# A change to a kernel

A Trainium2 kernel in Tile. Each change is traced through the code before it is run; then its result is given, and at the end why.

## The inputs

From the reference program:

~~~python
D_MODEL = 2048
BATCH = 1
SEQ = 256
DEPTH = 1
PLE_DIM = 256
R_HEADS = 16
R_HEAD = 64
R_WIDTH = R_HEADS * R_HEAD
DECAY_LORA = 64
AAA_LORA = 64
GATE_LORA = 160
R_GN_EPS = 64e-5
RWKV_COLS = 3 * R_WIDTH + DECAY_LORA + AAA_LORA + GATE_LORA
M_HEADS = 8
M_QK = 64
M_V = 128
M_WIDTH = M_HEADS * M_V
CONV_K = 4
CHUNK = 128
M_NORM_EPS = 1e-6
MLSTM_COLS = 2 * M_HEADS * M_QK + 2 * M_WIDTH + 2 * M_HEADS
GATE_COLS = 2 * D_MODEL
IN_COLS = RWKV_COLS + MLSTM_COLS + GATE_COLS
N_GROUPS = 4
EXPERTS_PER_GROUP = 8
N_EXPERTS = N_GROUPS * EXPERTS_PER_GROUP
TOP_K = 2
D_EXPERT = 512
MOE_BLOCK = 128
LN_EPS = 1e-5
ALPHA = (2 * DEPTH) ** 0.25
BETA = (8 * DEPTH) ** -0.25
kernel_name = 'hybrid_rwkv7_mlstm_hmoe_block'
F32 = jnp.float32
~~~

The reference program's inputs, by name, type and shape:

~~~text
x: float32 [1, 256, 2048]
p: float32 [1, 1, 256, 256]
w_in: float32 [1, 2048, 10544]
mu_shift: float32 [1, 3360]
w0: float32 [1, 1024]
w_w2: float32 [1, 64, 1024]
a0: float32 [1, 1024]
w_a2: float32 [1, 64, 1024]
w_g2: float32 [1, 160, 1024]
k_k: float32 [1, 1024]
k_a: float32 [1, 1024]
r_k: float32 [1, 16, 64]
lnx_w: float32 [1, 1024]
lnx_b: float32 [1, 1024]
conv_w: float32 [1, 4, 1024]
conv_b: float32 [1, 1024]
i_bias: float32 [1, 8]
f_bias: float32 [1, 8]
mh_w: float32 [1, 1024]
b_gate: float32 [1, 4096]
w_br: float32 [1, 1024, 2048]
w_bm: float32 [1, 1024, 2048]
w_out: float32 [1, 2048, 2048]
ln1_w: float32 [1, 2048]
ln1_b: float32 [1, 2048]
w_rg: float32 [1, 2048, 4]
b_rg: float32 [1, 4]
w_re: float32 [1, 2048, 32]
b_re: float32 [1, 32]
w_gate: float32 [1, 32, 2048, 512]
w_up: float32 [1, 32, 2048, 512]
w_down: float32 [1, 32, 512, 2048]
w_pg: float32 [1, 2048, 2048]
w_ple: float32 [1, 256, 2048]
ln2_w: float32 [1, 2048]
ln2_b: float32 [1, 2048]
~~~

## The kernel

This version passes the check below. Parts that the changes do not touch are left out, as marked.

~~~python
import math
from collections import deque
from contextlib import ExitStack, nullcontext
import numpy as np
import concourse.bass as bass
import concourse.tile as tile
from concourse import mybir
from concourse._compat import with_exitstack
FT = mybir.dt.float32
FR = mybir.dt.float32r
I32 = mybir.dt.int32
AF = mybir.ActivationFunctionType
OP = mybir.AluOpType
# ... lines 14 to 16 left out
T = 256
# ... lines 18 to 30 left out
for _name, _w in (("ident", 128), ("tris", 128), ("tri", 128), ("blk", 128), ("ones", 128),
                  ("io32", 32), ("eye32", 32), ("eye64", 64), ("nm1", 64), ("lv", 320), ("room", 64),
                  ("row4", 2), ("tile", 1), ("m64", 128)):
# ... lines 34 to 41 left out
def _constants():
# ... lines 43 to 47 left out
    put("ident", p == j)
# ... lines 49 to 56 left out
    put("m64", np.concatenate([i < k, i <= k], 1))
    put("lv", np.concatenate([((i // b) % 2 == 1) & (k // b == i // b - 1) for b in (2, 4, 8, 16, 32)], 1))
# ... lines 59 to 70 left out
        30, 31]
N_32, N_64, N_96 = 17, 9, 7
NPG = 206
AHEAD = 4
SPARE = 16
# ... lines 76 to 83 stand in the diff
    if len(dims) > 1:
        names = "abcde"[:len(dims)]
        ap = ap.rearrange("p (%s) -> p %s" % (" ".join(names), " ".join(names)),
                          **{m: d for m, d in zip(names, dims)})
    return ap
@with_exitstack
def hybrid_block(ctx: ExitStack, tc: tile.TileContext, xt, xp, vec, cst, sel8, rows, ln1c, pt, w_lora, w_rkv, w_qk,
                 w_mv, w_o, w_gt, lw, lg1, w_br, w_bm, w_out, ifb, w_rt, b_rt, w_gu0, w_gu2, w_dn, w_pg, out):
    nc = tc.nc
    pe, act, dve, pool, sp = nc.tensor, nc.scalar, nc.vector, nc.gpsimd, nc.sync
    mm = pe.matmul
    sb = ctx.enter_context(tc.tile_pool(name="sb", bufs=1))
    ps = ctx.enter_context(tc.tile_pool(name="ps", bufs=1, space=bass.MemoryType.PSUM))
# ... lines 97 to 99 left out
    def bank():
        return ps.tile([128, 512], FT, name="mps", tag="m", bufs=4)
    def big(i, dt=FT):
        return sb.tile([128, 4096], dt, name=f"B{i}", tag=f"B{i}")
    B = [big(i, FR if i in (2, 7, 8, 9) else FT) for i in range(12)]
# ... lines 105 to 109 left out
    def passing(dt=FT):
        return sb.tile([128, 1280], dt, name="R", tag="R")
    R0 = passing()
    def cst_(name, w=None, o=0):
        return C[:, _CST[name] + o:_CST[name] + o + (w or 128)]
# ... lines 115 to 121 stand in the diff
    wh = [_carve(B[7], 512 * i, 512) for i in range(4)]
    wl = [_carve(B[7], 2048 + 512 * i, 512) for i in range(4)]
    xraw = _carve(B[3], 0, 16, 256)
    eps_r = sm[:, 0:1]
    eps_m = sm[:, 1:2]
# ... lines 127 to 140 left out
    def unit(kind, srcs, nk, ncol, mv, evac):
        u = len(units)
        units.append((kind, nk, ncol, mv, evac))
        n = 2 if kind == "T" else 1
        for k in range(0, nk, 2 * n):
            loads.append((ncol, srcs[:, k:k + 2 * n, :]))
            subs.extend([(u, k, len(loads) - 1), (u, k + n, len(loads) - 1)])
    def issue(n):
        while state["dma"] < min(n, len(loads)):
# ... lines 150 to 156 left out
    def split(n):
        while state["split"] < min(n, len(subs)):
            i = state["split"]
            u, k, d = subs[i]
            w = units[u][2] * (2 if units[u][0] == "T" else 1)
            second = i > 0 and subs[i - 1][2] == d
            src, h = wraw[d % 4][:, second * w:second * w + w], wh[i % 4][:, :w]
            act.activation(h, src, AF.Copy)
            dve.tensor_tensor(wl[i % 4][:, :w], src, h.bitcast(FT), op=OP.subtract)
# ... lines 166 to 168 left out
    mixers, evacs, later = [], [], []
    clock = {"wait": 0}
    def empty(n=1, every=False):
        while n and evacs:
            try:
                next(evacs[0])
# ... lines 175 to 178 left out
    def advance():
        empty()
        if not mixers:
            return
        if clock["wait"] > 0:
            clock["wait"] -= 1
            return
        while mixers:
            try:
                n = next(mixers[0])
            except StopIteration:
                mixers.pop(0)
                continue
            if n:
                clock["wait"] = n - 1
                return
    def drain():
        empty(100, True)
        while mixers:
            try:
                next(mixers[0])
            except StopIteration:
                mixers.pop(0)
    def run(hi):
        i = state["sub"]
        while i < len(subs) and subs[i][0] < hi:
            u, k, _ = subs[i]
# ... lines 206 to 211 left out
            pt_ = state["ps"]
            h, l = wh[i % 4], wl[i % 4]
            while mv is of_y and free["y"] < k // 2:
                advance()
            first, last = k == 0, k + (2 if kind == "T" else 1) == nk
            if kind == "T":
                for k in (k, k + 1):
                    x, o = mv(k), (k % 2) * ncol
                    for c in range(ncol // 128):
                        w = slice(o + c * 128, o + c * 128 + 128)
                        mm(pt_[:, c], h[:, w], x.rearrange("p a t -> p (a t)"), start=k == 0, stop=False)
                        mm(pt_[:, c, :256], l[:, w], x[:, 0], start=False, stop=k == nk - 1)
            else:
                x = mv(k)
                mh, ml = x[:, 0], x[:, 1]
                def block(tb, mh=mh, ml=ml, h=h, l=l, first=first, last=last, o=pt_):
                    o, ts_ = o[:, tb, :], slice(tb * 128, tb * 128 + 128)
# ... lines 229 to 232 left out
                if u == len(units) - 1 and k >= 12:
                    later.append(block)
                else:
                    block(1)
            if last and later:
                empty(100, True)
                close(pt_, later)
            elif last:
                empty(100, True)
                evacs.append(evac(pt_))
# ... lines 243 to 245 left out
    F0, F1, K0, K1, K2 = B[0], B[1], B[3], B[4], B[5]
    zr = _carve(F0, 0, 2, 256)
    zk = _carve(F0, 512, 2, 256)
    zv = _carve(F0, 1024, 2, 4, 2, 64)
    aa = _carve(F0, 2048, 2, 256)
    kp = _carve(F0, 2560, 2, 256)
    ss = _carve(F0, 3072, 2, 256)
    kk_ = _carve(F0, 3584, 2, 256)
    cs = _carve(F1, 0, 8, 65)
    e1 = _carve(F1, 520, 8, 65)
# ... lines 256 to 286 stand in the diff
        act.activation(dst, p_[:, :n, 256:], AF.Copy)
        dve.tensor_tensor(dst, dst, p_[:, :n, :256], op=OP.add)
        return dst
    def total_slow(p_, dst=None):
        dst = tmp[0] if dst is None else dst
        n = dst.shape[1]
        act.activation(dst, p_[:, :n, 256:], AF.Copy)
        yield
        dve.tensor_tensor(dst, dst, p_[:, :n, :256], op=OP.add)
        yield
        return dst
    def shift_mix(dst, src, mu, omu):
        act.activation(dst, src, AF.Identity, bias=0.0, scale=omu)
        dve.scalar_tensor_tensor(dst[:, 1:], src[:, :255], mu, dst[:, 1:], op0=OP.mult, op1=OP.add)
    def shift_chunks(dst, src, mu, omu):
        s = src.rearrange("p (j n) -> p j n", n=64)
        act.activation(dst, s, AF.Identity, bias=0.0, scale=omu)
# ... lines 304 to 307 left out
    def evac_lora(u):
        def f(p_):
            if u == 0:
                t = total(p_)
# ... lines 312 to 315 left out
            total(p_, igfg[:, None, :])
# ... lines 317 to 319 left out
            for z in (zg0, zg1):
                act.activation(z, z, AF.Tanh, scale=0.5)
                dve.tensor_scalar(z, z, 0.5, 0.5, op0=OP.mult, op1=OP.add)
        return f
    def evac_mixed(g, w):
        name, lock, old = (("mu_r", "zr", g - 1), ("mu_k", "zr", g - 1), ("mu_v", "zv", g - 2))[w]
        dst = (zr, zk, zv[:, g % 2])[w]
        def f(p_):
            t = yield from total_slow(p_)
            while free[lock] < old:
                yield
            for c in range(2):
                (shift_chunks if w == 2 else shift_mix)(dst[:, :, c] if w == 2 else dst[:, c], t[:, c],
# ... lines 333 to 342 stand in the diff
        yield Y_PRO[0]
        pw, pa, *pg = (bank() for _ in range(4))
        for c in range(2):
            mm(pg[c][:, :256], lwt[:, 256 + c * 128:384 + c * 128], zg0, start=True, stop=False)
        for c in range(2):
            o, w = slice(c * 256, c * 256 + 256), slice(c * 128, c * 128 + 128)
            mm(pw[:, o], lwt[:64, w], zl[:64], start=True, stop=True)
            mm(pa[:, o], lwt[64:, w], zl[64:], start=True, stop=True)
        for c in range(2):
            n = slice(64 * c, 64 * c + 64)
            mm(pg[c][:, :256], lg1t[n], zg1[n], start=False, stop=True)
        for c in range(2):
            act.activation(cs[:, 4 * c:4 * c + 4, 1:], pw[:, c * 256:c * 256 + 256].rearrange(
                "p (t n) -> p t n", t=4), AF.Tanh, scale=0.5, bias=v_("w0", 2 * g + c))
        yield Y_PRO[1]
        pn = bank()
        mm(pn, cst_("blk"), ss.rearrange("p c t -> p (c t)"), start=True, stop=True)
        if g < 3:
            pool.dma_start(lwt, lw[g + 1])
            pool.dma_start(lg1t, lg1[g + 1])
        for c in range(2):
# ... lines 364 to 370 stand in the diff
        dve.tensor_copy(mid, cs[:, :, 32:33])
        yield Y_PRO[3]
        act.activation(ss.rearrange("p c t -> p (c t)"), pn, AF.Sqrt)
        dve.tensor_tensor(cs, cs, mid.to_broadcast([128, 8, 65]), op=OP.subtract)
        yield Y_PRO[4]
        act.activation(e1, cs, AF.Exp, scale=-0.5 * CDEC)
        dve.tensor_scalar(ss, ss, 1e-12, None, op0=OP.max)
        yield Y_PRO[5]
        act.activation(cs, cs, AF.Exp, scale=0.5 * CDEC)
# ... lines 380 to 382 left out
        for c in range(2):
            act.activation(kp[:, c], aa[:, c], AF.Identity, bias=V1[:, 27 + 2 * g + c:28 + 2 * g + c],
                           scale=v_("k_a", 2 * g + c))
# ... lines 386 to 399 left out
        for c in range(2):
            dve.scalar_tensor_tensor(Q[:, :, c], s3(aa)[:, c], 0.5, c3(cs[:, :, 1:])[:, c], op0=OP.mult, op1=OP.mult)
        yield Y_PRO[12]
        dve.tensor_tensor(by(PR[:, :, 0]), s3(kk_), c3(e1[:, :, :64]), op=OP.mult)
        yield Y_PRO[13]
        dve.tensor_tensor(by(PR[:, :, 1]), s3(zr), c3(e1[:, :, 1:]), op=OP.mult)
        yield Y_PRO[14]
        for c in range(2):
            dve.scalar_tensor_tensor(zr[:, c], zr[:, c], v_("r_k", 2 * g + c), kp[:, c], op0=OP.mult,
                                     op1=OP.mult)
        e1c = e1.rearrange("p (c s) n -> p c s n", s=4)
# ... lines 411 to 419 stand in the diff
        act.activation(vN.rearrange("p j n -> p (j n)"), pv, AF.Copy)
        for w, a in ((0, Q), (1, Kp)):
            pq = bank()
            for j in range(3):
                pe.transpose(pq[:, j * 128:j * 128 + 128], tok(a, j), ident)
            act.activation(QK[:, w].rearrange("p j n -> p (j n)"), pq[:, :384], AF.Copy)
        pb = bank()
        mm(pb, cst_("blk"), zr.rearrange("p c t -> p (c t)"), start=True, stop=True)
# ... lines 428 to 584 stand in the diff
        yT = ysq.rearrange("p s h n -> p (s h n)").rearrange("p (c t) -> p c t", c=2)
        pyc = py.rearrange("p (j c n) -> p c j n", j=4, c=2)
        for c, q in quads:
# ... lines 588 to 603 stand in the diff
    sgq = _carve(F0, 3072, 4, 256)
    vm_ = _carve(F1, 0, 2, 8, 129)
    igfg = _carve(R0, 512, 256)
    lif = sm[:, 8:40].rearrange("p (s w h) -> p s w h", s=2, w=2)
    acol = sm[:, 40:56].rearrange("p (s h) -> p s h", s=2)
# ... lines 609 to 614 left out
    grow = _carve(K1, 0, 256)
    onesr = _carve(K1, 256, 256)
    Mrow = _carve(K1, 512, 256)
    sel = _carve(K1, 768, 8, 128)
    gpad = _carve(K2, 2560, 2, 128)
    ew = [_carve(K1, 1792, 384), _carve(K1, 2176, 384)]
    hmean = _carve(K1, 2560, 2, 8)
    hrstd = _carve(K1, 2576, 2, 8)
    yTm = _carve(K1, 2592, 2, 256)
    hN = _carve(K2, 0, 2, 8, 128)
    hmv = _carve(K2, 2048, 2, 8, 2)
    hst = _carve(K2, 2080, 6)
    def evac_qk(u):
        w = u // 2
# ... lines 629 to 635 stand in the diff
                d = dst[:, i % 4]
                act.activation(d, src, AF.Identity, scale=v_("cw3", i), bias=v_("conv_b", i))
                for j in range(1, 4):
                    if j == 2:
                        yield
# ... lines 641 to 644 left out
            if u % 2:
                yield
                act.activation(sgq, dst, AF.Tanh, scale=0.5)
                yield
                dve.scalar_tensor_tensor(dst, sgq, 1.0, dst, op0=OP.add, op1=OP.mult)
# ... lines 650 to 656 stand in the diff
                               AF.Copy)
                yield
            if w == 0:
                pool.memset(vm_[:, :, :, 128:129], 1.0)
            else:
                mixers.append(mlstm())
# ... lines 663 to 668 stand in the diff
            dve.tensor_scalar(t, t, 0.5, 0.5, op0=OP.mult, op1=OP.add)
            free["o"] = u
        return f
    def mlstm():
        y8 = big(3, FR)
        ym.append(_carve(y8, 0, 8, 2, 256))
# ... lines 675 to 678 left out
        for tb in range(2):
            pe.transpose(pc[:, tb * 128:tb * 128 + 128], igfg[:, tb * 128:tb * 128 + 128], ident)
        for tb in range(2):
# ... lines 682 to 685 left out
        act.activation(lt1, lt1, AF.Exp, scale=-1.0)
        dve.tensor_scalar(lt2, lt1, 1.0, None, op0=OP.add)
        dve.tensor_scalar(acol, lt2, -1.0, None, op0=OP.add)
        dve.tensor_tensor(lt1, lt1, acol, op=OP.subtract)
# ... lines 690 to 692 left out
        dve.tensor_tensor(lt1, lt1, lt2, op=OP.subtract)
        yield 4
        pa = bank()
        mm(pa[:, :8], cst_("tri"), lt1[:, 0], start=True, stop=True)
        mm(pa[:, 8:16], cst_("ones"), lt1[:, 0], start=True, stop=False)
        mm(pa[:, 8:16], cst_("tri"), lt1[:, 1], start=False, stop=True)
        dve.tensor_copy(acol.rearrange("p s h -> p (s h)"), pa[:, :16])
        dve.tensor_tensor(gcol, lif[:, :, 0, :], acol, op=OP.subtract)
# ... lines 701 to 703 left out
        pg = bank()
        for tb in range(2):
            pe.transpose(pg[:, tb * 128:tb * 128 + 128], gpad[:, tb], ident)
        dve.tensor_copy(grow, pg[:, :256])
        dve.tensor_tensor_scan(Mrow, onesr, grow, -3.0e38, op0=OP.mult, op1=OP.max)
        yield 1
        pm = bank()
        for tb in range(2):
            pe.transpose(pm[:, tb * 8:tb * 8 + 8], Mrow[:8, tb * 128:tb * 128 + 128], ident[:8, :8])
        dve.tensor_tensor(mcol.rearrange("p s h -> p (s h)"), pm[:, :16],
                          acol.rearrange("p s h -> p (s h)"), op=OP.add)
        act.activation(mcol, mcol, AF.Exp, scale=-1.0)
# ... lines 716 to 718 left out
        def scores(h):
            c, n, o = h // 2, *(slice(64 * i, 64 * i + 64) for i in (h % 2, 1 - h % 2))
# ... lines 721 to 731 left out
        def finish(h):
            e = ew[h % 2]
            ed = e.rearrange("p (a b) -> p a b", b=128)
            dve.tensor_tensor(ed[:, ::2, :], ed[:, ::2, :], cst_("tri")[:, None, :].to_broadcast([128, 2, 128]),
# ... lines 736 to 747 left out
        def copy_out(h):
            pn2 = pair(h)
            del held[h]
            for tb in range(2):
                act.activation(hN[:, tb, h, :], pn2[:, tb, :128], AF.Copy, scale=den[:, tb:tb + 1])
# ... lines 753 to 774 left out
        while free["o"] < 3:
            yield 1
        for h2 in range(5):
# ... lines 778 to 786 left out
            py = bank()
# ... lines 788 to 799 left out
    def evac_gate(u):
        def f(p_):
            t = yield from total_slow(p_, gates[u // 8][:, 2 * u % 16:2 * u % 16 + 2])
            for c in range(2):
                act.activation(t[:, c], t[:, c], AF.Tanh, scale=0.5, bias=v_("b_gate", 2 * u + c))
                yield
        return f
# ... lines 807 to 848 left out
        for tb in range(2):
# ... lines 850 to 852 left out
    def close(p_, blocks):
# ... lines 854 to 871 left out
        add_rows(3, 1, p_)
# ... lines 873 to 876 left out
    def evac_out(u):
        def f(p_):
            x1, = xa
            if u == 0:
                held.extend(bank() for _ in range(4))
            for tb in range(2):
                add_rows(u, tb, p_)
# ... lines 884 to 887 left out
            for half in range(2):
                pz, k0 = held[1 + (2 * u + half) % 3], 4 * u + 2 * half
                for tb in range(2):
                    for j in range(2):
                        pe.transpose(pz[:, j * 256 + tb * 128:j * 256 + tb * 128 + 128],
                                     x1[:, tb, (k0 + j) * 128:(k0 + j) * 128 + 128], ident)
                act.activation(fl(xrT[:, k0 % 8:k0 % 8 + 2]), pz, AF.Copy)
# ... lines 895 to 907 left out
    for e in (*range(NE - 2), NE - 1):
        seq += [("gu", e, q) for q in QS]
        seq += [("pg", PG_AT.index(e), 0)] if e in PG_AT else []
        seq += [("dn", e, 0), ("dn", e, 1)]
    parts = ("gu", 0, 3)
    seq.remove(parts)
    homes = [(B[11], 2048, 2048), (C, _CST["eye64"], 512), (C, _CST["tri"], 256), (B[11], 512, 512)]
# ... lines 915 to 927 left out
    idle, at = deque((9, 0, 1, 2, 3, 10, 6, 5, 7, 4)), {}
    sp_count = {}
    def load(key, n, x=None, q_=None):
        kind, e, q = key
        w, sp = place(n), q_ or nc.sync
        of = lambda a, i: a[e, i] if x is None else a[bass.ds(x, 1), i].rearrange("o p f -> (o p) f")
        if kind == "pg":
# ... lines 935 to 941 left out
    def fetch(n=99):
        n = min(n, len(idle), len(seq) - len(at))
        while n:
            keys, e = [], seq[len(at)][1]
            kind = seq[len(at)][0]
            cond = kind != "pg" and e > 1
# ... lines 948 to 950 left out
            while n and len(at) < len(seq) and (seq[len(at)][0] == "pg") == (kind == "pg") and seq[len(at)][1] == e:
                key = seq[len(at)]
                at[key] = idle.popleft()
                keys.append(key)
# ... lines 955 to 971 left out
    def release(*keys):
        idle.extend(at[key] for key in keys)
    of_ym = lambda k: ym[0][:, k]
    def u_mixed(g, *ws):
        for w in ws:
# ... lines 977 to 997 stand in the diff
        unit("N", w_mv[w], 16, 512, of_x, evac_mv(w))
    for u in range(4):
        unit("T", w_o[u], 16, 256, of_x, evac_o(u))
    n_in = len(units)
    for u in range(8):
        unit("T", w_br[u], 8, 256, of_y, evac_br(u))
    n_br = len(units)
    for u in range(8):
        unit("T", w_bm[u], 8, 256, of_ym, evac_bm(u))
# ... lines 1007 to 1009 left out
    for u in range(4):
        unit("N", w_out[u], 16, 512, of_mix, evac_out(u))
# ... lines 1012 to 1021 left out
    sp.dma_start(m64, cst[:, NCST - 128:])
    pool.dma_start(lwt, lw[0])
    pool.dma_start(lg1t, lg1[0])
    pool.dma_start(ifbt.rearrange("p w h -> p (w h)"), ifb.to_broadcast([128, 16]))
# ... lines 1026 to 1030 left out
        dve.tensor_scalar(V1[:, 27:], V[:, _VEC["k_a"]:_VEC["k_a"] + 8], -1.0, 1.0, op0=OP.mult, op1=OP.add)
    def part_x(q):
        s, d = slice(4 * q, 4 * q + 4), xm[q // 2][:, 4 * (q % 2):4 * (q % 2) + 4]
        act.activation(d[:, :, 0], xraw[:, s], AF.Copy)
        dve.tensor_tensor(d[:, :, 1], xraw[:, s], d[:, :, 0].bitcast(FT), op=OP.subtract)
    part_x(0)
# ... lines 1037 to 1043 stand in the diff
    rw = passing()
    wrt = _carve(rw, 0, 16, 36)
    brt = _carve(rw, 576, 36)
    ptT = _carve(M, 256, 2, 256)
    sp.dma_start(wrt, w_rt)
    sp.dma_start(ptT, pt)
    sp.dma_start(brt, b_rt.to_broadcast([128, 36]))
# ... lines 1051 to 1054 left out
    def fold(w, dst, sum_):
        dve.tensor_tensor(dst, wrt, lnc[:, w, :, None].to_broadcast([128, 16, 36]), op=OP.mult)
        dve.tensor_reduce(sum_, dst.rearrange("p k c -> p c k"), axis=AX.X, op=OP.add)
    def fold_sums():
        pz = bank()
        mm(pz[:, :36], cst_("ones"), wsum, start=True, stop=True)
        mm(pz[:, 64:100], cst_("ones"), bsum, start=True, stop=True)
        dve.tensor_copy(wsum, pz[:, :36])
        dve.tensor_tensor(brt, brt, pz[:, 64:100], op=OP.add)
        dve.tensor_tensor(bsum[:, :32], cst_("io32", 32), cst_("eye32", 32), op=OP.mult)
        dve.tensor_reduce(ec, bsum[:, :32], axis=AX.X, op=OP.add)
    for u, k, f in ((5, 6, lambda: fold(1, wb, bsum)), (7, 6, lambda: fold(0, wrt, wsum)), (8, 3, fold_sums)):
        at_step[subs.index((n_br + u, k, next(d for a, b, d in subs if (a, b) == (n_br + u, k))))] = f
    run(n_bm)
    x1 = _carve(big(8), 0, 2, 2048)
    xa.append(x1)
    for tb in range(2):
# ... lines 1072 to 1078 left out
    for tb in range(2):
# ... lines 1080 to 1083 left out
    for tb in range(2):
        dve.scalar_tensor_tensor(lgt[:, tb], wsum, nmu[:, tb], brt, op0=OP.mult, op1=OP.add)
    for tb in range(2):
# ... lines 1087 to 1089 left out
    homes.append((rq, 0, 768))
    load_parts(3, 5)
    for q in range(4):
        o = slice(512 * q, 512 * q + 512)
        for tb in range(2):
            act.activation(x1[:, tb, o], x1[:, tb, o], AF.Identity, scale=mv[:, tb, 1:2], bias=nmu[:, tb])
    x1T = []
    def turn_all():
        for k0 in range(0, 16, 2):
            pt_ = bank()
            for j in range(2):
                for tb in range(2):
                    pe.transpose(pt_[:, j * 256 + tb * 128:j * 256 + tb * 128 + 128],
                                 x1[:, tb, (k0 + j) * 128:(k0 + j) * 128 + 128], ident)
            for j in range(2):
                src, w, b = pt_[:, j * 256:j * 256 + 256], lnc[:, 0, k0 + j:k0 + j + 1], lnc[:, 1, k0 + j:k0 + j + 1]
                if j:
                    dve.tensor_scalar(x1T[0][:, k0 + j], src, w, b, op0=OP.mult, op1=OP.add)
                else:
                    act.activation(x1T[0][:, k0 + j], src, AF.Identity, scale=w, bias=b)
        for k0 in range(0, 16, 4):
            for tb in range(2):
                pt_ = bank()
                for i in range(4):
                    pe.transpose(pt_[:, 128 * i:128 * i + 128], x1T[0][:, k0 + i, tb * 128:tb * 128 + 128], ident)
                src = pt_.rearrange("t (k p) -> t k p", k=4)
                dst = acc[:, tb].rearrange("t (p k) -> t k p", k=16)[:, k0:k0 + 4, :]
                dve.scalar_tensor_tensor(dst, src, ALPHA, dst, op0=OP.mult, op1=OP.add)
    def ple(u):
        n = min(NPG, D - NPG * u)
        o = slice(NPG * u, NPG * u + n)
        w, wp = (_carve(place(at["pg", u, 0]), *a) for a in ((0, 16, NPG), (16 * NPG, 2, NPG)))
# ... lines 1122 to 1128 left out
        for tb in range(2):
# ... lines 1130 to 1132 left out
        release(("pg", u, 0))
        if u == len(PG_AT) - 1:
            idle.append(x_at)
        fetch()
        sg = _carve(flat(xgo[0]), 0, 2, NPG)[:, :, :n]
        act.activation(sg, pp, AF.Tanh, scale=0.5)
# ... lines 1139 to 1141 left out
    def rt(*dims):
        n = int(np.prod(dims))
        a = _carve(M, ro[0], *dims)
        ro[0] += n
        return a
    def first_max(src, n, top, sel_):
        tmp = rt(2, n)
        t1 = rt(2, 1)
        dve.tensor_reduce(top, src, axis=AX.X, op=OP.max)
        dve.tensor_tensor(tmp, src, top.to_broadcast([128, 2, n]), op=OP.is_equal)
        dve.tensor_tensor(tmp, tmp, cst_("io32", n)[:, None, :].to_broadcast([128, 2, n]), op=OP.mult)
        dve.tensor_reduce(t1, tmp, axis=AX.X, op=OP.min)
        dve.tensor_tensor(sel_, tmp, t1.to_broadcast([128, 2, n]), op=OP.is_equal)
# ... lines 1155 to 1208 left out
        dve.tensor_tensor(s1, s1, w1.to_broadcast([128, 2, 8]), op=OP.mult)
        dve.tensor_tensor(s2, s2, w2.to_broadcast([128, 2, 8]), op=OP.mult)
# ... lines 1211 to 1215 left out
    turned, one = _carve(rq, 768, 512, p1=32), _carve(st, 160, 32)
# ... lines 1217 to 1247 left out
        pz = bank()
# ... lines 1249 to 1281 left out
    def first(e, pz=None):
# ... lines 1283 to 1314 left out
        for tb in range(2):
# ... lines 1316 to 1329 left out
        for tb in range(2):
# ... lines 1331 to 1336 left out
        pz = bank() if pz is None else pz
        for tb in range(2):
# ... lines 1339 to 1344 left out
        pz = bank()
# ... lines 1346 to 1368 left out
    def hot_over(e, base, r, at=512):
# ... lines 1370 to 1374 left out
        for tb in range(2):
            pe.transpose(pw[:, tb * 128:tb * 128 + 128], oh[:, tb], ident)
        for tb in range(2):
# ... lines 1378 to 1385 left out
        act.activation(yh, pd, AF.Copy, scale=ws)
        dve.scalar_tensor_tensor(yl, pd, ws, yh.bitcast(FT), op0=OP.mult, op1=OP.subtract)
    def scatter_over(pd, r, zs, ws=wsl, *more):
        sets = [(_carve(r, 1024, 256), _carve(r, 0, 512), _carve(r, 512, 512)), *more]
# ... lines 1390 to 1392 left out
        for tb in range(2):
# ... lines 1394 to 1428 left out
    same = flat(xgo[1])[:, :128]
# ... lines 1430 to 1454 left out
        for tb in range(2):
# ... lines 1456 to 1460 left out
        for tb in range(2):
            dve.reciprocal(mv[:, tb, 1:2], mv[:, tb, 1:2])
        yield
        for tb in range(2):
# ... lines 1465 to 1478 left out
        for tb in range(2):
            mm(pw[:, :1], oh_l[:, tb, :], column(wts, NE - 1)[:, tb:tb + 1], start=tb == 0, stop=tb == 1)
        for tb in range(2):
# ... lines 1482 to 1489 left out
        pz = bank()
# ... lines 1491 to 1546 left out
        over, more = e > 1 and RANK[e] < N_32, e > 1 and RANK[e] < N_64
# ... lines 1548 to 1669 left out
    for _ in range(LAST_N):
# ... lines 1671 to 1694 left out
    tiles = lambda w, c: A(np.stack([kp(w[:, o:o + c], w.shape[0] // 128) for o in range(0, w.shape[1], c)]))
# ... lines 1696 to 1727 left out
    a["w_gt"] = tiles(w_in[:, 6448:], 256)
# ... lines 1729 to 1754 left out
def kernel(**inputs):
# ... lines 1756 to 1763 left out
    for name in _INS:
        a = laid[name]
        arrays[f"in_{name}_dram"] = a
        args.append(nc.dram_tensor(f"in_{name}_dram", a.shape, _mybir.dt.from_np(a.dtype), kind="ExternalInput").ap())
    for i, (shape, dtype) in enumerate(_OUTS):
        dt = _mybir.dt.from_np(_np.dtype(dtype))
        args.append(nc.dram_tensor(f"out_{i}_dram", shape, dt, kind="ExternalOutput").ap())
# ... lines 1771 to 1775 left out
~~~

## The check

Each version is built for the chip and then run in the instruction-level simulator with its race detector on. The run must end, and the outputs must be finite and agree with the reference within bounds. A version can fail by a data race, a semaphore race, a deadlock, NaN or inf, wrong values, a read of memory that it has not written, or a refusal by the build. The simulator fills memory that was never written with NaN and refuses most reads of bytes that still belong to an earlier tile. Tile gives a tile its slot at its first write; tiles of one tag take their slots in the order in which the code first writes them, while other ready work may be reordered; a deadlock over slots is found when the kernel is built. The race detector takes semaphore waits and drains, with what follows from them, as order. Queue order serves between TensorE's matmuls and transposes, except in the row-tile case below; on another engine it does not order a compute instruction's write after an earlier compute instruction's read, whatever the distance. It also counts as data races, when nothing orders them, two engines on one PSUM bank and 32-partition quadrant, reads included; two matmuls from different row tiles of one tiling mode into one bank and quadrant; and two Pool instructions in which different Q7 cores both read or both write the same 16 partitions, the cores being counted from each operand's start partition. A wait on an engine's compute instruction covers its earlier compute instructions. Most reads of SBUF or PSUM bytes last written under another tensor's name are refused, padding included.

## Change 1, to the kernel above

~~~diff
--- before.py
+++ after.py
@@ -76,8 +76,12 @@
 LN2_POOL = (0, 2, 4, 6)
 LAST_N = 3
 HOOK_W = (-15, -10, -5, 1, 7, 17)
-Y_M1, Y_TG = 1, 1
+Y_LV = (2, 2, 1, 1, 1, 1, 1, 1, 1, 1)
+Y_BA = 3
+Y_END = (2, 2, 2, 1, 1, 1, 1, 1, 1, 1, 2, 1, 1, 1, 1, 1, 1)
 Y_PRO = (1, 1, 1, 2, 1, 1, 2, 2, 1, 1, 1, 1, 1, 2, 1, 2)
+ORDER = (("m", 0, 0, 1, 2), ("m", 1, 2), ("g", 0), ("m", 1, 0, 1), ("g", 1, 2, 3, 4), ("m", 2, 2, 0, 1), ("g", 5, 6),
+         ("m", 3, 2), ("g", 7), ("m", 3, 0, 1), ("g", 8, 9, 10, 11, 12, 13, 14, 15))
 def _carve(t, off, *dims, p0=0, p1=128):
     n = int(np.prod(dims))
     ap = t[p0:p1, off:off + n]
@@ -115,7 +119,7 @@
     def v_(name, i):
         return V[:, _VEC[name] + i:_VEC[name] + i + 1]
     ident = cst_("ident")
-    m64 = _carve(B[5], 2048, 128)
+    m64 = _carve(B[1], 2584, 128)
     bdmask = m64.bitcast(I32)
     xm = [_carve(B[8 + i], 0, 8, 2, 256) for i in range(2)]
     wraw = [_carve(B[6], 1024 * i, 1024) for i in range(4)]
@@ -256,31 +260,26 @@
     resets = _carve(F1, 1040, 8, 65)
     Q = _carve(F1, 1560, 4, 2, 64)
     Kp = _carve(F1, 2072, 4, 2, 64)
-    PR = _carve(K1, 0, 4, 2, 2, 64)
-    bon = _carve(K1, 1024, 2, 256)
-    gg = _carve(K1, 1536, 2, 256)
-    yN = _carve(K1, 2048, 4, 2, 64)
-    ysq = _carve(K1, 2560, 2, 4, 64)
-    Sj = _carve(K1, 3616, 2, 3, 64)
-    IE = _carve(K1, 3360, 2, 2, 64)
-    scal = _carve(K1, 3328, 2, 3)
-    mean = _carve(K1, 3336, 2, 4)
-    rstd = _carve(K1, 3344, 2, 4)
     mid = _carve(K1, 3352, 8, 1)
-    BA = _carve(K2, 0, 2, 4, 4, 64)
-    Tm = _carve(K0, 0, 4, 2, 64)
     Gm = _carve(K0, 512, 4, 2, 64)
     M1 = _carve(K0, 1024, 2, 4, 64)
-    UW = _carve(K0, 512, 2, 448)
-    Xs = _carve(K0, 1536, 2, 4, 64)
-    PT = _carve(K0, 2048, 3, 128)
-    vN = _carve(K0, 2560, 4, 128)
-    QK = _carve(K0, 3072, 2, 3, 128)
+    dims = {"PR": (4, 2, 2, 64), "bon": (2, 256), "yN": (4, 2, 64), "ysq": (2, 4, 64), "Sj": (2, 3, 64), "IE": (2, 2, 64),
+            "scal": (2, 3), "mean": (2, 4), "rstd": (2, 4), "BA": (2, 4, 4, 64), "Tm": (4, 2, 64), "UW": (2, 448),
+            "Xs": (2, 4, 64), "PT": (3, 128), "vN": (4, 128), "QK": (2, 3, 128), "gg0": (256,), "gg1": (256,)}
+    homes_a = {"PR": (K1, 0), "bon": (K1, 1024), "gg0": (K1, 1536), "gg1": (K1, 1792), "yN": (K1, 2048), "ysq": (K1, 2560),
+               "scal": (K1, 3328), "mean": (K1, 3336), "rstd": (K1, 3344), "IE": (K1, 3360), "Sj": (K1, 3616),
+               "BA": (K2, 0), "Tm": (K0, 0), "UW": (K0, 512), "Xs": (K0, 1536), "PT": (K0, 2048), "vN": (K0, 2560),
+               "QK": (K0, 3072)}
+    homes_b = {"PR": (F1, 2712), "bon": (F1, 0), "gg0": (K0, 3840), "gg1": (F1, 3736), "yN": (F0, 2304), "ysq": (K0, 512),
+               "scal": (K1, 3072), "mean": (K1, 3080), "rstd": (K1, 3088), "IE": (F0, 2048), "Sj": (F0, 3712),
+               "BA": (K2, 2048), "Tm": (F0, 3200), "UW": (F1, 1560), "Xs": (K1, 2560), "PT": (F0, 2816), "vN": (F1, 512),
+               "QK": (F0, 2048)}
+    sets = [{n: _carve(*h[n], *d) for n, d in dims.items()} for h in (homes_a, homes_b)]
     yr = _carve(B[2], 0, 8, 2, 256)
     of_x, of_y = (lambda k: xm[k // 8][:, k % 8]), (lambda k: yr[:, k])
     tmp = [_carve(R0, 768, 2, 256)]
     gates = [_carve(B[10], 0, 16, 256), _carve(B[11], 0, 16, 256)]
-    free = {"zr": -1, "zv": -1, "Q": -1, "o": -1, "y": -1}
+    free = {"zr": -1, "zv": -1, "end": -1, "o": -1, "y": -1}
     def total(p_, dst=None):
         dst = tmp[0] if dst is None else dst
         n = dst.shape[1]
@@ -333,10 +332,19 @@
                                                         *vm(name, 2 * g + c))
                 yield
             if w == (1 if g else 2):
-                mixers.append(rwkv(g))
+                mixers.append(opening(g))
+                if g % 2:
+                    mixers.append(closing(g - 1, g))
         return f
-    def rwkv(g):
+    half = (slice(0, 64), slice(64, 128))
+    quads = [(c, q) for c in range(2) for q in range(2)]
+    tok = lambda a, j: a[:, j].rearrange("p c n -> p (c n)")
+    bc = lambda a, n: a[:, None, :].to_broadcast([128, n, 64])
+    quarter = lambda p_, o=0: p_[:, o:o + 256].rearrange("p (j n) -> p j n", n=64)
+    def opening(g):
         zvg = zv[:, g % 2]
+        PR, bon, scal, BA, Tm, PT, vN, QK = (sets[g % 2][n] for n in ("PR", "bon", "scal", "BA", "Tm", "PT", "vN", "QK"))
+        gg = [sets[g % 2]["gg%d" % c] for c in range(2)]
         pool.memset(cs[:, :, 0:1], 0.0)
         for c in range(2):
             act.activation(ss[:, c], zk[:, c], AF.Square, scale=v_("k_k", 2 * g + c))
@@ -364,7 +372,7 @@
             act.activation(aa[:, c], pa[:, c * 256:c * 256 + 256], AF.Tanh, scale=0.5, bias=v_("a0", 2 * g + c))
         yield Y_PRO[2]
         for c in range(2):
-            act.activation(gg[:, c], pg[c][:, :256], AF.Copy)
+            act.activation(gg[c], pg[c][:, :256], AF.Copy)
         dve.tensor_scalar(cs[:, :, 1:], cs[:, :, 1:], 1.0, None, op0=OP.add)
         csf = cs.rearrange("p s n -> p (s n)")
         dve.tensor_tensor_scan(csf, resets.rearrange("p s n -> p (s n)"), csf, 0.0, op0=OP.mult, op1=OP.add)
@@ -411,9 +419,6 @@
         csc = cs.rearrange("p (c s) n -> p c s n", s=4)
         dve.tensor_tensor(scal, e1c[:, :, :3, 64], csc[:, :, 1:, 0], op=OP.mult)
         yield Y_PRO[15]
-        half = (slice(0, 64), slice(64, 128))
-        quads = [(c, q) for c in range(2) for q in range(2)]
-        tok = lambda a, j: a[:, j].rearrange("p c n -> p (c n)")
         pv = bank()
         for j in range(4):
             pe.transpose(pv[:, j * 128:j * 128 + 128], tok(zvg, j), ident)
@@ -428,157 +433,173 @@
         dve.tensor_tensor(s3(bon), pb.rearrange("p (c s n) -> p c s n", c=2, s=4), by(zvg), op=OP.mult)
         free["zr"] = free["zv"] = g
         yield 2
-        for tb in range(2):
-            pBs = (bank(), bank())
+        pBs = [(bank(), bank()) for _ in range(2)]
+        for tb in range(2):
             for i in range(2):
                 j = 2 * tb + i
                 for w, a in enumerate((Kp, Q)):
                     o = 256 * i + 128 * w
                     for c, q in quads:
-                        mm(pBs[q][half[c], o:o + 128].rearrange("p (w t) -> p w t", w=2), a[half[q], j, c, :],
+                        mm(pBs[tb][q][half[c], o:o + 128].rearrange("p (w t) -> p w t", w=2), a[half[q], j, c, :],
                            PR[half[q], j, :, c, :], start=True, stop=True)
+        for tb in range(2):
             for q in range(2):
                 dve.copy_predicated(
                     BA[:, q, 2 * tb:2 * tb + 2].rearrange("p i (a w) n -> p (i a) (w n)", a=2),
-                    bdmask[:, None, :].to_broadcast([128, 4, 128]), pBs[q].rearrange("p (a n) -> p a n", a=4))
-            yield 2
+                    bdmask[:, None, :].to_broadcast([128, 4, 128]), pBs[tb][q].rearrange("p (a n) -> p a n", a=4))
+        yield Y_BA
         pA = (bank(), bank())
         for j in range(4):
             for c, q in quads:
                 mm(pA[q][half[c], 64 * j:64 * j + 64], PR[half[q], j, 0, c, :],
                    Q[half[q], j, c, :], start=True, stop=True)
-        free["Q"] = g
         pp = bank()
         for j in range(3):
             pe.transpose(pp[:, j * 128:j * 128 + 128], PR[:, j + 1, 0].rearrange("p c n -> p (c n)"), ident)
         act.activation(PT.rearrange("p j n -> p (j n)"), pp[:, :384], AF.Copy)
-        bc = lambda a, n: a[:, None, :].to_broadcast([128, n, 64])
-        quarter = lambda p_: p_[:, :256].rearrange("p (j n) -> p j n", n=64)
         for q in range(2):
             dve.tensor_tensor(Tm[:, :, q], quarter(pA[q]), bc(cst_("nm1", 64), 4), op=OP.mult)
         tf = Tm.rearrange("p j q n -> p (j q) n")
         dve.tensor_tensor(tf, tf, bc(cst_("eye64", 64), 8), op=OP.add)
         yield 2
-        def turn_T():
-            pz = bank()
-            for j in range(4):
-                pe.transpose(pz[:, 128 * j:128 * j + 128], tok(Tm, j), ident)
-            act.activation(Gm.rearrange("p j c n -> p (j c n)"), pz, AF.Copy)
-        for lv in range(5):
-            pm = (bank(), bank())
-            for j in range(4):
-                for c, q in quads:
-                    mm(pm[c][half[q], 64 * j:64 * j + 64], BA[half[c], q, j, 2, :], Tm[half[c], j, q, :], start=True,
-                       stop=True)
-            if lv == 0:
-                px = bank()
+    def closing(a, b):
+        ends = [ending(g) for g in (a, b)]
+        for k in range(11):
+            X = bank(), bank()
+            up, down_ = (sets[(k + i) % 2] for i in range(2))
+            if k:
+                Tm = down_["Tm"]
+                for j in range(4):
+                    for c, q in quads:
+                        mm(X[q][half[c], 256 + 64 * j:320 + 64 * j], Gm[half[q], j, c, :], M1[half[q], c, j, :],
+                           start=True, stop=True)
                 for q in range(2):
-                    for j in range(4):
-                        for c in range(2):
-                            o = 256 * q + 64 * j
-                            mm(px[half[c], o:o + 64], BA[half[c], q, j, 0, :], vN[half[c], j, half[q]], start=True,
-                               stop=True)
-                act.activation(Xs.rearrange("p q j n -> p (q j n)"), px, AF.Copy)
-            turn_T()
-            for c in range(2):
-                dve.tensor_tensor(M1[:, c], quarter(pm[c]), bc(cst_("lv", 64, lv * 64), 4), op=OP.mult)
-            yield Y_M1
-            pt_ = (bank(), bank())
-            for j in range(4):
-                for c, q in quads:
-                    mm(pt_[q][half[c], 64 * j:64 * j + 64], Gm[half[q], j, c, :], M1[half[q], c, j, :], start=True,
-                       stop=True)
-            for q in range(2):
-                dve.tensor_tensor(Tm[:, :, q], Tm[:, :, q], quarter(pt_[q]), op=OP.subtract)
-            yield Y_TG
-        pU = (bank(), bank())
+                    dve.tensor_tensor(Tm[:, :, q], Tm[:, :, q], quarter(X[q], 256), op=OP.subtract)
+            if k < 10:
+                Tm, BA, Xs, vN = (up[n] for n in ("Tm", "BA", "Xs", "vN"))
+                for j in range(4):
+                    for c, q in quads:
+                        mm(X[c][half[q], 64 * j:64 * j + 64], BA[half[c], q, j, 2, :], Tm[half[c], j, q, :], start=True,
+                           stop=True)
+                if k < 2:
+                    px = bank()
+                    for q in range(2):
+                        for j in range(4):
+                            for c in range(2):
+                                o = 256 * q + 64 * j
+                                mm(px[half[c], o:o + 64], BA[half[c], q, j, 0, :], vN[half[c], j, half[q]], start=True,
+                                   stop=True)
+                    act.activation(Xs.rearrange("p q j n -> p (q j n)"), px, AF.Copy)
+                pz = bank()
+                for j in range(4):
+                    pe.transpose(pz[:, 128 * j:128 * j + 128], tok(Tm, j), ident)
+                act.activation(Gm.rearrange("p j c n -> p (j c n)"), pz, AF.Copy)
+                for c in range(2):
+                    dve.tensor_tensor(M1[:, c], quarter(X[c]), bc(cst_("lv", 64, k // 2 * 64), 4), op=OP.mult)
+                yield Y_LV[k]
+            else:
+                yield next(ends[0])
+        while ends:
+            w = 0
+            for e in list(ends):
+                n = next(e, 0)
+                if not n:
+                    ends.remove(e)
+                w = max(w, n)
+            if w:
+                yield w
+    def ending(g):
+        PR, bon, yN, ysq, Sj, IE, scal, mean, rstd, BA, Tm, UW, Xs, PT, vN, QK = (sets[g % 2][n] for n in (
+            "PR", "bon", "yN", "ysq", "Sj", "IE", "scal", "mean", "rstd", "BA", "Tm", "UW", "Xs", "PT", "vN", "QK"))
+        wait = iter(Y_END)
+        P = (bank(), bank())
         for q in range(2):
             for j in range(4):
                 for c in range(2):
-                    mm(pU[q][half[c], 64 * j:64 * j + 64], Tm[half[c], j, q, :], BA[half[c], q, j, 3, :], start=True,
+                    mm(P[q][half[c], 64 * j:64 * j + 64], Tm[half[c], j, q, :], BA[half[c], q, j, 3, :], start=True,
                        stop=True)
             for j in range(3):
                 for c in range(2):
                     o = 256 + 64 * j
-                    mm(pU[q][half[c], o:o + 64], Tm[half[c], j, q, :], QK[half[c], 0, j, half[q]], start=True,
+                    mm(P[q][half[c], o:o + 64], Tm[half[c], j, q, :], QK[half[c], 0, j, half[q]], start=True,
                        stop=True)
-        act.activation(UW[:, 0], pU[0][:, :448], AF.Copy, scale=-1.0)
-        dve.tensor_scalar(UW[:, 1], pU[1][:, :448], -1.0, None, op0=OP.mult)
-        yield 2
-        pG, pE = (bank(), bank()), (bank(), bank())
+        act.activation(UW[:, 0], P[0][:, :448], AF.Copy, scale=-1.0)
+        dve.tensor_scalar(UW[:, 1], P[1][:, :448], -1.0, None, op0=OP.mult)
+        yield next(wait)
+        P = (bank(), bank())
         for j in range(3):
             for w in range(2):
                 for c, q in quads:
                     o = 256 + 64 * j
                     lhs, rhs = ((QK[half[c], 1, j, half[q]], vN[half[c], j, half[q]]) if w == 0 else
                                 (UW[half[c], q, o:o + 64], Xs[half[c], q, j, :]))
-                    mm(pG[c][half[q], 64 * j:64 * j + 64], lhs, rhs, start=w == 0, stop=w == 1)
+                    mm(P[c][half[q], 64 * j:64 * j + 64], lhs, rhs, start=w == 0, stop=w == 1)
         for j in (1, 2):
             for c, q in quads:
-                o = 128 + 64 * j
-                mm(pE[c][half[q], o:o + 64], PT[half[c], j - 1, half[q]], UW[half[c], q, 256 + 64 * j:320 + 64 * j],
+                o = 320 + 64 * j
+                mm(P[c][half[q], o:o + 64], PT[half[c], j - 1, half[q]], UW[half[c], q, 256 + 64 * j:320 + 64 * j],
                    start=True, stop=True)
         for j in (1, 2, 3):
             for c, q in quads:
-                o = 64 * j - 64
-                mm(pE[c][half[q], o:o + 64], PT[half[c], j - 1, half[q]], UW[half[c], q, 64 * j:64 * j + 64],
+                o = 128 + 64 * j
+                mm(P[c][half[q], o:o + 64], PT[half[c], j - 1, half[q]], UW[half[c], q, 64 * j:64 * j + 64],
                    start=True, stop=True)
         for c in range(2):
-            dve.tensor_tensor(Sj[:, c], pG[c][:, :192].rearrange("p (j n) -> p j n", n=64),
+            dve.tensor_tensor(Sj[:, c], P[c][:, :192].rearrange("p (j n) -> p j n", n=64),
                               scal[:, c, :, None].to_broadcast([128, 3, 64]), op=OP.mult)
         for c in range(2):
-            dve.tensor_tensor(IE[:, c], pE[c][:, 192:320].rearrange("p (j n) -> p j n", n=64),
+            dve.tensor_tensor(IE[:, c], P[c][:, 384:].rearrange("p (j n) -> p j n", n=64),
                               bc(cst_("eye64", 64), 2), op=OP.add)
         for c in range(2):
             h = PR[:, 1:, 1, c, :]
-            dve.tensor_tensor(h, h, pE[c][:, :192].rearrange("p (j n) -> p j n", n=64), op=OP.add)
-        yield 2
-        pI, pY = bank(), (bank(), bank())
-        pick_I = lambda p_, j: [mm(p_[half[q], 64 * c:64 * c + 64], IE[half[q], c, j - 1, :], Sj[half[q], c, j - 1, :],
-                                   start=True, stop=True) for c in range(2) for q in range(2)]
-        pick_I(pI, 1)
+            dve.tensor_tensor(h, h, P[c][:, 192:384].rearrange("p (j n) -> p j n", n=64), op=OP.add)
+        yield next(wait)
+        P = (bank(), bank())
+        pick_I = lambda o, j: [mm(P[0][half[q], o + 64 * c:o + 64 * c + 64], IE[half[q], c, j - 1, :],
+                                  Sj[half[q], c, j - 1, :], start=True, stop=True) for c in range(2) for q in range(2)]
+        pick_I(256, 1)
         for j in range(4):
             for w in range(2):
                 for c, q in quads:
                     lhs, rhs = ((BA[half[c], q, j, 1, :], vN[half[c], j, half[q]]) if w == 0 else
                                 (UW[half[c], q, 64 * j:64 * j + 64], Xs[half[c], q, j, :]))
-                    mm(pY[q][half[c ^ q], 64 * j:64 * j + 64], lhs, rhs, start=w == 0, stop=w == 1)
+                    mm(P[q][half[c ^ q], 64 * j:64 * j + 64], lhs, rhs, start=w == 0, stop=w == 1)
         for c in range(2):
-            dve.scalar_tensor_tensor(Sj[:, c, 1], pI[:, 64 * c:64 * c + 64], scal[:, c, 1:2], Sj[:, c, 1], op0=OP.mult,
-                                     op1=OP.add)
+            dve.scalar_tensor_tensor(Sj[:, c, 1], P[0][:, 256 + 64 * c:320 + 64 * c], scal[:, c, 1:2], Sj[:, c, 1],
+                                     op0=OP.mult, op1=OP.add)
         for q in range(2):
-            act.activation(yN[:, :, q], quarter(pY[q]), AF.Copy)
-        yield 2
-        pI, py = bank(), (bank(), bank())
-        pick_I(pI, 2)
-        pick_y = lambda j: [mm(py[q][half[c ^ q], 64 * j - 64:64 * j], PR[half[q], j, 1, c, :], Sj[half[q], c, j - 1, :],
+            act.activation(yN[:, :, q], quarter(P[q]), AF.Copy)
+        yield next(wait)
+        P = (bank(), bank())
+        pick_I(256, 2)
+        pick_y = lambda j: [mm(P[q][half[c ^ q], 64 * j - 64:64 * j], PR[half[q], j, 1, c, :], Sj[half[q], c, j - 1, :],
                                start=True, stop=True) for c, q in quads]
         pick_y(1)
         pick_y(2)
         for c in range(2):
-            dve.scalar_tensor_tensor(Sj[:, c, 2], pI[:, 64 * c:64 * c + 64], scal[:, c, 2:3], Sj[:, c, 2], op0=OP.mult,
-                                     op1=OP.add)
-        yield 1
+            dve.scalar_tensor_tensor(Sj[:, c, 2], P[0][:, 256 + 64 * c:320 + 64 * c], scal[:, c, 2:3], Sj[:, c, 2],
+                                     op0=OP.mult, op1=OP.add)
+        yield next(wait)
         pick_y(3)
         for q in range(2):
-            dve.tensor_tensor(yN[:, 1:, q], yN[:, 1:, q], py[q][:, :192].rearrange("p (j n) -> p j n", n=64), op=OP.add)
-        yield 1
+            dve.tensor_tensor(yN[:, 1:, q], yN[:, 1:, q], P[q][:, :192].rearrange("p (j n) -> p j n", n=64), op=OP.add)
+        yield next(wait)
         y = yN.rearrange("p j q n -> p (j q) n")
         flat8 = lambda a: a.rearrange("p b n -> p (b n)")
         dve.tensor_reduce(flat8(mean), y, axis=AX.X, op=OP.add)
         dve.tensor_scalar(mean, mean, -1.0 / 64, None, op0=OP.mult)
-        yield 1
+        yield next(wait)
         dve.tensor_tensor(y, y, flat8(mean)[:, :, None].to_broadcast([128, 8, 64]), op=OP.add)
-        yield 1
+        yield next(wait)
         act.activation(ysq.rearrange("p s h n -> p (s h) n"), y, AF.Square)
-        yield 1
+        yield next(wait)
         dve.tensor_reduce(flat8(rstd), ysq.rearrange("p s h n -> p (s h) n"), axis=AX.X, op=OP.add)
-        yield 1
+        yield next(wait)
         act.activation(rstd, rstd, AF.Sqrt, scale=1.0 / 64, bias=eps_r)
-        yield 1
+        yield next(wait)
         dve.reciprocal(rstd, rstd)
         dve.tensor_tensor(y, y, flat8(rstd)[:, :, None].to_broadcast([128, 8, 64]), op=OP.mult)
-        yield 2
+        yield next(wait)
         py = bank()
         for j in range(4):
             pe.transpose(py[:, 128 * j:128 * j + 128], yN[:, j].rearrange("p q n -> p (q n)"), ident)
@@ -588,16 +609,20 @@
             act.activation(yT[half[q], c].rearrange("p (j n) -> p j n", j=4), pyc[half[q], c ^ q], AF.Identity,
                            scale=v_("lnx_w", 2 * g + c)[half[q]], bias=v_("lnx_b", 2 * g + c)[half[q]])
             if q:
-                yield 1
+                yield next(wait)
         dve.tensor_tensor(yT, yT, bon, op=OP.add)
-        dve.tensor_tensor(yT, yT, gg, op=OP.mult)
-        yield 1
+        yield next(wait)
+        for c in range(2):
+            dve.tensor_tensor(yT[:, c], yT[:, c], sets[g % 2]["gg%d" % c], op=OP.mult)
+        yield next(wait)
         hi, lo_ = (yr[:, 2 * g:2 * g + 2, n] for n in range(2))
         act.activation(hi, yT, AF.Copy)
-        yield 1
+        yield next(wait)
         dve.tensor_tensor(lo_, yT, hi.bitcast(FT), op=OP.subtract)
         free["y"] = g
-        yield 1
+        if g % 2:
+            free["end"] = g
+        yield next(wait)
     qT = _carve(F1, 2584, 4, 256)
     kT = _carve(F0, 0, 4, 256)
     so = _carve(F0, 1024, 8, 256)
@@ -629,7 +654,7 @@
         dst = (qT, kT)[w]
         def f(p_):
             t = yield from total_slow(p_)
-            while free["zr"] < 3:
+            while free["end"] < 3:
                 yield
             for c in range(2):
                 src, i = t[:, c], 2 * u + c
@@ -650,7 +675,7 @@
         return f
     def evac_mv(w):
         def f(p_):
-            while free["Q"] < 3:
+            while free["end"] < 3:
                 yield
             for tb in range(2):
                 act.activation(vm_[:, tb, 4 * w:4 * w + 4, :128], p_[:, tb].rearrange("p (h n) -> p h n", h=4),
@@ -663,6 +688,8 @@
         return f
     def evac_o(u):
         def f(p_):
+            while free["end"] < 3:
+                yield
             t = yield from total_slow(p_, so[:, 2 * u:2 * u + 2])
             act.activation(t, t, AF.Tanh, scale=0.5)
             yield
@@ -977,21 +1004,11 @@
             unit("T", w_rkv[w, g], 16, 256, of_x, evac_mixed(g, w))
     def u_gt(*us):
         for u in us:
-            for n in range(2):
-                unit("T", w_gt[2 * u + n], 16, 256, of_x, evac_gate(2 * u + n))
+            unit("T", w_gt[u], 16, 256, of_x, evac_gate(u))
     unit("T", w_lora[:, :, :256], 16, 256, of_x, evac_lora(0))
     unit("T", w_lora[:, :, 256:], 16, 128, of_x, evac_lora(1))
-    u_mixed(0, 0, 1, 2)
-    u_mixed(1, 2)
-    u_gt(0, 1)
-    u_mixed(1, 0, 1)
-    u_gt(2, 3)
-    u_mixed(2, 2)
-    u_mixed(3, 2)
-    u_mixed(2, 0, 1)
-    u_gt(4, 5)
-    u_mixed(3, 0, 1)
-    u_gt(6, 7)
+    for what, *a in ORDER:
+        (u_mixed if what == "m" else u_gt)(*a)
     for u in range(4):
         unit("T", w_qk[u], 16, 256, of_x, evac_qk(u))
     for w in range(2):
@@ -1037,7 +1054,8 @@
     at_step.update({1: lambda: part_x(1), 3: lambda: part_x(2), 5: lambda: part_x(3), 6: vec_ready})
     pool.memset(resets, 1.0)
     pool.memset(resets[:, :, 0:1], 0.0)
-    pool.memset(BA.rearrange("p a b c d -> p (a b c d)"), 0.0)
+    for s_ in sets:
+        pool.memset(s_["BA"].rearrange("p a b c d -> p (a b c d)"), 0.0)
     run(n_in)
     run(n_br)
     drain()
~~~

### Trace

1. Hunks in order.
- Constants: `Y_LV` (10), `Y_BA`, `Y_END` (17), `ORDER`.
- `m64` moves from B[5] 2048 to B[1] (F1) 2584..2712.
- The RWKV scratch becomes two sets, `homes_a` and `homes_b`. `Gm` (K0 512..1024) and `M1` (K0 1024..1536) are shared. `free["Q"]` becomes `free["end"]`.
- `evac_mixed` queues `opening(g)`, and after odd g `closing(g-1, g)`.
- `opening`: `gg` is split and four `pBs` banks are live at once.
- `closing`: 11 interleaved level steps on banks `X`, `px`, `pz`.
- `ending`: `pU`, `pG`, `pE`, `pI`, `pY`, `py` are merged into pairs `P`.
- `evac_qk`, `evac_mv`, `evac_o` spin on `free["end"]`.
- Units are reordered by `ORDER`. Both `BA` are zeroed.

2. Set b on F0 and F1, with mixers in the order O0, O1, C01, O2, O3, C23.
- `IE` b 2048..2304, `yN` b 2304..2816 and `QK` b 2048..2816 alias. `QK` b lies on `aa` and `kp` c0, which are last read by the `Q` and `zr*kp` lines before the `QK` copy. The matmuls of ending stage 2 read `QK` before `IE` is written, and `yN` is written in stage 3.
- `PT` b 2816..3200 and `Tm` b 3200..3712 lie on `kp`, `ss`, `kk_`, which are dead by then. `Sj` b takes 3712..4096.
- `bon` b F1 0..512 and `vN` b 512..1024 lie on `cs` and `e1`, last read in the `scal` line. They end below `resets` at 1040.
- `UW` b 1560..2456 lies on `Q` and `Kp`, last read by `pA` in O1. Then `m64` 2584..2712, `PR` b 2712..3736, `gg1` 3736..3992, all disjoint.
- O2 overwrites these bytes only after C01 is exhausted, since `advance` pops mixers in order.

3. Set b on K0, K1, K2.
- `gg0` b K0 3840..4096 follows `QK` a (3072..3840). `BA` b is K2 2048..4096.
- `Xs` b K1 2560..3072 is `ysq` a. `ysq` b K0 512..1024 is `UW` a q0 and `Gm`.
- Ending a runs one step ahead: its stage 1 at k=10, then each round does a(n+1), b(n). b reads `Xs` in stages 2 and 3, and a writes `ysq` at stage 8. a reads `UW` up to stage 3, and b writes `ysq` at stage 8.
- At k=10 the `Gm`/`M1` matmuls precede `next(ends[0])`, which writes `UW` a over them. Tile orders that write after those reads.

4. `m64` equals the first 128 columns of `qT` (2584). `evac_qk` writes `qT` only after `free["end"] >= 3`, and the last `copy_predicated` is in O3.

5. Level logic. k=0: `up` is a, level 0, `Xs` a. k=1: `down_` = sets[0] is updated, `up` is b, level 0, `Xs` b. k=9: a is updated, `up` is b at level 4. k=10: `down_` = sets[1] is updated. Each set gets five levels, and `lv` offset `k // 2 * 64` peaks at 256 of 320.

6. Yields in `ending`: 12 before `py`, 2 inside `quads`, then 3 plus the last gives 18 by a loose count. Recount before `py`: stages 1 to 5, mean, add, square, reduce, sqrt, scale = 11. Then 2, then four (`bon`, `gg`, `hi`, final). The total is 17, equal to `len(Y_END)`. All entries are nonzero, so `if not n` fires only at exhaustion.

7. Locks. `evac_mixed(1, w=2)` needs `zv >= -1`. (2, w=2) needs `zv >= 0` and writes slot 0 after O0. (3, w=2) needs `zv >= 1`. r and k for g need `free["zr"] = g-1`, set in O(g-1). `zr`, `zk`, `zv` occupy F0 0..2048, clear of set b. The handling of a spinning evac inside `empty` (lines 175 to 178) is left out.

8. Slots, tag "m", bufs=4. `pBs` needs exactly four, and all are released by `copy_predicated`. In `closing` k<2: `X0`, `X1`, `px`, `pz` = 4. In ending rounds: a's stage-4 `P` is held over one yield while b takes 2, total 4. a's stage 5 reuses its `P`, so b4 takes two freed slots. Later, `py` a is held over a yield, and `py` b is taken only after a's last read of it. No cycle appears.

9. Row tiles in one bank. The Trainium skill, page "PSUM — Partial Sum Buffer", states that two TensorE writes from different row tiles of one tiling mode into one bank and quadrant collide, and that software must order them. The row tile is the operands' start partition.
- `closing`: update `mm(X[q][half[c], 256+...], Gm[half[q]...])`: bank q, row tile q. Level `mm(X[c][half[q], ...], BA[half[c]...])`: bank c, row tile c. Each bank sees one row tile.
- `px[half[c]]` from `half[c]`: row tile equals output half, so different row tiles hit different quadrants.
- Ending stage 1: `P[q][half[c]]` from `half[c]`, diagonal again.
- Stage 2: `P[c][half[q]]` from `half[c]` for G and both E groups, so one row tile per bank.
- Stage 4: `pick_I` writes `P[0][half[q]]` from `half[q]`. `pick_y` writes `P[q][half[c ^ q]]` from `half[q]`, so `P[0]` gets row tile 0 on both halves: (c=1, q=0) writes `P[0][64:128]` from rows 0..64, while `pick_I` q=1 wrote `P[0][64:128]` from rows 64..128. These are two row tiles in one bank, on quadrants 2 and 3.

10. Is anything ordering that pair? `pick_I(256, 2)` waits on the DVE writes of `Sj[:, c, 1]` and the bank slot. Its last matmul (c=1, q=1) is row 64 into partitions 64..128. `pick_y(1)` follows directly and reads `PR[..., 1, 1, c]` and `Sj[..., 0]`, both written in stage 2. No wait on TensorE's own `pick_I` arises from those operands. The columns are disjoint (256..384 against 0..64), and the pair has only queue order, which the check does not accept across row tiles. All are 64×64 tiles, one tiling mode. In the removed code `pI` was its own `bank()`, and that separation is gone.

11. Stage 3: `pick_I(256, 1)` on `P[0]` is diagonal. The Y matmuls write `P[q][half[c ^ q]]` from `half[c]`, so for q=0 `P[0][half[c]]` is diagonal too. Each quadrant of `P[0]` keeps one row tile, so this stage is clean and the fault belongs to stage 4.

12. Accumulation bits. Stage 2: per j, w=0 with `start` covers both halves, then w=1 adds before the next `start`. The E groups start after G has finished. Stage 3: `pick_I` is complete before the Y groups start. DVE and ACT reads of `P[0]` fall in one tile, which Tile serialises. `pick_y(3)` writes `P[0]` after the DVE read of it, again different engines on one tile.

13. Build legality. The new DVE operands take one PSUM input each and start at partition 0. No tile grows. `u_gt` covers indices 0..15 once each.

14. Weighing. Aliasing, yields and slot counts close on the printed lines. The build should pass. The first fault is in ending(0), stage 4: `pick_I(256, 2)` (row tile 64) and `pick_y(1)` (row tile 0) write the same bank `P[0]`, partitions 64..128, with queue order only. It arises on every schedule unless a wait or drain that covers `pick_I` happens to fall between them. The forecast is a data race, reported as a PSUM bank conflict across row tiles.

Verdict before the run: it fails with a data race (chance of passing: 10 in 100).

### Result

The version failed with a data race.

~~~text
PsumBankConflict: PSUM bank conflict (core 0): PE WRITE(mps_2431) and the earlier PE WRITE(mps_2431) both use PSUM bank 7, partitions 64-95, and nothing orders them: the earlier instruction is PE instruction #1662 and engine PE is only synchronized with PE instructions through #1598. PSUM collision: two Tensor Engine matmuls from different row tiles (stationary operands at SBUF partitions 64 and 0, tiling mode 64x64) write the same PSUM bank quadrant (partitions 64-127 and 64-127) without ordering. The PE array runs different row tiles of one tiling mode concurrently; on trn2 this is NRT error 1004 (PSUM_COLLISION) at 4 or more fp32 columns per matmul and silently wrong sums at 1-2 columns.
Prior Instruction I-2436 :  PE Matmult out=[dt.float32@mps_2431_set+33088:[[512, 64], [1, 64]]] in=[dt.float32@B4_67_set+266016:[[4096, 64], [1, 64]], dt.float32@B4_67_set+265696:[[4096, 64], [1, 64]]] start_tensor_calc=True stop_tensor_calc=True tile_size=(64, 64) tile_position=(64, 64) 
Current Instruction I-2439 :  PE Matmult out=[dt.float32@mps_2431_set+32768:[[512, 64], [1, 64]]] in=[dt.float32@B4_67_set+3808:[[4096, 64], [1, 64]], dt.float32@B4_67_set+448:[[4096, 64], [1, 64]]] start_tensor_calc=True stop_tensor_calc=True tile_size=(64, 64) tile_position=(0, 64) 
~~~

## Trying a fix

Steps 9 and 10 found it: in `mps_2431`, I-2436 is `pick_I(256, 2)` at c=1, q=1, column 320, and I-2439 is `pick_y(1)` at c=1, q=0, column 0. Stage 4's `pick_I` needs its own bank; the diagonal stage 3 may keep sharing.

~~~diff
--- before.py
+++ after.py
@@ -556,7 +556,7 @@
         yield next(wait)
         P = (bank(), bank())
-        pick_I = lambda o, j: [mm(P[0][half[q], o + 64 * c:o + 64 * c + 64], IE[half[q], c, j - 1, :],
+        pick_I = lambda p_, o, j: [mm(p_[half[q], o + 64 * c:o + 64 * c + 64], IE[half[q], c, j - 1, :],
                                   Sj[half[q], c, j - 1, :], start=True, stop=True) for c in range(2) for q in range(2)]
-        pick_I(256, 1)
+        pick_I(P[0], 256, 1)
         for j in range(4):
             for w in range(2):
@@ -571,6 +571,6 @@
             act.activation(yN[:, :, q], quarter(P[q]), AF.Copy)
         yield next(wait)
-        P = (bank(), bank())
-        pick_I(256, 2)
+        pI, P = bank(), (bank(), bank())
+        pick_I(pI, 256, 2)
         pick_y = lambda j: [mm(P[q][half[c ^ q], 64 * j - 64:64 * j], PR[half[q], j, 1, c, :], Sj[half[q], c, j - 1, :],
                                start=True, stop=True) for c, q in quads]
@@ -578,5 +578,5 @@
         pick_y(2)
         for c in range(2):
-            dve.scalar_tensor_tensor(Sj[:, c, 2], P[0][:, 256 + 64 * c:320 + 64 * c], scal[:, c, 2:3], Sj[:, c, 2],
+            dve.scalar_tensor_tensor(Sj[:, c, 2], pI[:, 256 + 64 * c:320 + 64 * c], scal[:, c, 2:3], Sj[:, c, 2],
                                      op0=OP.mult, op1=OP.add)
         yield next(wait)
~~~

In stage 4, `P[0]` then holds only row tile 0 and `P[1]` only row tile 64, while `pI` is diagonal. The new risk is slots: stage 4 takes three of four, and the other ending's stage 3 takes two while `P` is held. `pI` is freed by the `Sj[:, c, 2]` update, before `pick_y(3)`, so no cycle is expected. A second fault in the aliased sets, hidden so far, remains possible. Chance of passing: 85 in 100.

The patched version passed the check.

The run confirms that a separate bank for stage 4's `pick_I` removes the collision, and that four slots of tag "m" still suffice with stage 4 taking three. The patch cures the fault, since no bank quadrant there sees two row tiles; it was not run on a chip. It gives up part of the merging: stage 4 holds a third bank until `Sj[:, c, 2]` is updated. Giving `pick_I` a bank per `q` within `P`, with that read split by half, would be another place to mend.

## Why change 1 failed

The rule that decides it comes from the Trainium skill, page "PSUM — Partial Sum Buffer": TensorE writes from different row tiles of one tiling mode into one bank and quadrant need ordering by software. Before the change, `pI` was a `bank()` of its own, apart from `py`.

A chip would be harmed too: the page reports error 1004 from 4 fp32 columns per matmul, and these write 64 (not run on a chip).

The trace in hindsight. Steps 9 and 10 decided it, and they hold. Step 11 rightly cleared stage 3, whose layout the patched version keeps.

Two slips that change no result. Step 2 says that `Q` and `Kp` are last read by `pA`, but `pA` reads `PR` and `Q`; `Kp` is last read by the `pBs` matmuls just before it. Step 3 says `ysq` b "is `UW` a q0 and `Gm`". `UW` a q0 spans 512..960, so 960..1024 is the start of q1. Both are last read in stage 3.

Step 7 rested on the left-out body of `empty`, and step 8 counted slots without the left-out allocation in `run`. The build succeeded. The patched version keeps the aliasing and the locks and needs one slot more in stage 4 than step 8 counted, and its pass settles all three for the check, build and simulator together (not run on a chip). No second fault showed.

To carry over. When separate PSUM tiles are merged into one bank, list for each bank and 32-partition quadrant the start partition of the operands of every matmul that writes there. Two row tiles of one tiling mode in the same bank and quadrant with only queue order between them can collide, even at disjoint columns.
